# A change to a kernel

A Trainium2 kernel in Tile. Each change is traced through the code before it is run; then its result is given, and at the end why.

## The inputs

From the reference program:

~~~python
D_MODEL = 1024
BATCH = 1
SEQ = 1024
DEPTH = 1
HEAD_DIM = 64
FOX_HEADS = 8
NSA_HEADS = 8
NSA_KV_GROUPS = 2
NSA_REP = NSA_HEADS // NSA_KV_GROUPS
CMP_BLOCK = 32
CMP_STRIDE = 16
CMP_HIDDEN = 256
SLC_BLOCK = 64
SLC_TOPK = 16
WINDOW = 512
Q_BLOCK = 128
REL_BUCKETS = 32
REL_MAX_DIST = 128
D_FF = 4 * D_MODEL
RMS_EPS = 1e-6
NEG_INF = -1e30
FORCED_SCORE = 1e4
SCALE = HEAD_DIM ** -0.5
FOX_W = FOX_HEADS * HEAD_DIM
NSA_W = NSA_HEADS * HEAD_DIM
KV_W = NSA_KV_GROUPS * HEAD_DIM
IN_SPLITS = (FOX_W, FOX_W, FOX_W, FOX_HEADS,
             NSA_W, KV_W, KV_W, KV_W, KV_W, KV_W, KV_W, 3 * NSA_HEADS,
             D_MODEL, D_MODEL)
IN_WIDTH = sum(IN_SPLITS)
kernel_name = "hybrid_fox_nsa_gated_block"
_drawn_inputs = setup_inputs
def setup_inputs(seed: int = 0) -> dict:
    key = jax.random.key(seed)
    ks = jax.random.split(key, 20)
    def w(k, shape, fan_in):
        return jax.random.normal(k, shape, jnp.float32) * fan_in ** -0.5
    def gain(k, shape):
        return 1.0 + 0.05 * jax.random.normal(k, shape, jnp.float32)
    nrm = lambda k, shape: jax.random.normal(k, shape, jnp.float32)
    L = DEPTH
    return {
        "x": nrm(ks[0], (BATCH, SEQ, D_MODEL)),
        "rel_bias_table": 0.5 * nrm(ks[1], (REL_BUCKETS, NSA_HEADS)),
        "g_attn": gain(ks[2], (L, D_MODEL)),
        "w_in": w(ks[3], (L, D_MODEL, IN_WIDTH), D_MODEL),
        "b_forget": 3.0 + 0.5 * nrm(ks[4], (L, FOX_HEADS)),
        "cmp_pe_k": 0.5 * nrm(ks[5], (L, CMP_BLOCK, HEAD_DIM)),
        "cmp_w1_k": w(ks[6], (L, CMP_BLOCK * HEAD_DIM, CMP_HIDDEN), CMP_BLOCK * HEAD_DIM),
        "cmp_w2_k": w(ks[7], (L, CMP_HIDDEN, HEAD_DIM), CMP_HIDDEN),
        "cmp_pe_v": 0.5 * nrm(ks[8], (L, CMP_BLOCK, HEAD_DIM)),
        "cmp_w1_v": w(ks[9], (L, CMP_BLOCK * HEAD_DIM, CMP_HIDDEN), CMP_BLOCK * HEAD_DIM),
        "cmp_w2_v": w(ks[10], (L, CMP_HIDDEN, HEAD_DIM), CMP_HIDDEN),
        "w_br_fox": w(ks[11], (L, FOX_W, D_MODEL), FOX_W),
        "w_br_nsa": w(ks[12], (L, NSA_W, D_MODEL), NSA_W),
        "w_out": w(ks[13], (L, D_MODEL, D_MODEL), D_MODEL),
        "g_mlp": gain(ks[14], (L, D_MODEL)),
        "w_ff1": w(ks[15], (L, D_MODEL, D_FF), D_MODEL),
        "w_ff2": w(ks[16], (L, D_FF, D_MODEL), D_FF),
        "g_final": gain(ks[17], (D_MODEL,)),
    }
def setup_inputs(seed=0):
    import zlib
    import numpy as np
    out = dict(_drawn_inputs(seed))
    spreads = {}
    factors = {'g_attn': 3.498, 'cmp_pe_k': 7.772}
    for name, (base, spread) in spreads.items():
        noise = np.random.default_rng([zlib.crc32(name.encode()), seed]).standard_normal(out[name].shape)
        drawn = base * np.exp(spread * noise) if base else spread * noise
        out[name] = __import__('jax').numpy.asarray(drawn.astype(out[name].dtype))
    for name, factor in factors.items():
        out[name] = (out[name] * factor).astype(out[name].dtype)
    return out
~~~

## The kernel

This version passes the check below. Parts that the changes do not touch are left out, as marked.

~~~python
import math
from contextlib import ExitStack, nullcontext
import numpy as np
import concourse.bass as bass
import concourse.tile as tile
from concourse import mybir
from concourse.masks import make_identity
F32 = mybir.dt.float32
FR = mybir.dt.float32r
BF = mybir.dt.bfloat16
AF = mybir.ActivationFunctionType
OP = mybir.AluOpType
PSUM = bass.MemoryType.PSUM
DRAM = bass.MemoryType.DRAM
P = 128
T = 1024
D = 1024
NT = 8
H = 512
HD = 64
NH = 8
# ... lines 22 to 28 left out
HUGE = 3.0e38
O_FQ, O_FK, O_FV, O_FL = 0, 512, 1024, 1536
O_NQ, O_KC, O_VC, O_KS, O_VS, O_KW, O_VW = 1544, 2056, 2184, 2312, 2440, 2568, 2696
O_NG, O_GA, O_GB = 2824, 2848, 3872
# ... lines 33 to 49 left out
class Steps:
    def __init__(self):
        self.steps, self.late, self.ws = [], [], []
    def add(self, cost, fn, w=None):
        if w is not None:
            self.ws.append((len(self.steps), w))
        self.steps.append((cost, fn))
        if cost:
            for e in self.late:
                e[0] -= cost
            while self.late and self.late[0][0] <= 0:
                _, c, f, w = self.late.pop(0)
                self.add(c, f, w)
    def after(self, wait, cost, fn, w=None):
# ... lines 64 to 68 left out
    def flush(self):
        while self.late:
            _, c, f, w = self.late.pop(0)
            self.add(c, f, w)
def interleave(a, b, lead=1.0):
    ta = sum(c for c, _ in a) or 1
    tb = sum(c for c, _ in b) or 1
    out, i, j, ca, cb = [], 0, 0, 0, 0
    while i < len(a) or j < len(b):
# ... lines 78 to 86 left out
def run(steps):
    for _, f in steps:
# ... lines 89 to 91 left out
class Kernel:
    def __init__(self, ctx, tc, a, out):
        self.ctx, self.tc, self.nc, self.a, self.out = ctx, tc, tc.nc, a, out
        self.w_in = a["w_in"]
        self.wq, self.seq, self.wpos, self.wloaded, self.wdone = [], [], {}, [], []
    def pools(self):
        tc, ctx = self.tc, self.ctx
        self.cp = ctx.enter_context(tc.tile_pool(name="const", bufs=1))
        self.small = ctx.enter_context(tc.tile_pool(name="small", bufs=2))
        self.dp = ctx.enter_context(tc.tile_pool(name="dram", bufs=1, space=DRAM))
        self.ps = ctx.enter_context(tc.tile_pool(name="ps", bufs=1, space=PSUM))
        self.wp = ctx.enter_context(tc.tile_pool(name="wp", bufs=2))
        self.big = ctx.enter_context(tc.tile_pool(name="big", bufs=4))
        self.accs = self.ps.tile([P, H], F32, tag="A", bufs=1, name="accs")
        self.an = 0
    def psS(self, name):
        return self.ps.tile([P, H], F32, tag="S", bufs=3, name=name)
    def psT(self, name):
# ... lines 110 to 113 left out
    def psP(self, name):
        return self.ps.tile([P, H], F32, tag="Pj", bufs=2, name=name)
    def mm(self, *a, **k):
        self.last = self.nc.tensor.matmul(*a, **k)
    def tr(self, *a, **k):
        self.last = self.nc.tensor.transpose(*a, **k)
    def wadd(self, parts, name, shape=(8, P), pool=None, gates=False, now=False):
        self.wq.append((parts, name, shape, pool, gates))
        if now:
            self.place(len(self.wq) - 1)
        return len(self.wq) - 1
    def place(self, w):
        if w not in self.wpos:
            self.wpos[w] = len(self.seq)
            self.seq.append(w)
    def commit(self, st):
        st.flush()
        for _, w in sorted(st.ws):
# ... lines 132 to 138 stand in the diff
            for sl, src in parts:
                self.nc.sync.dma_start(raw if sl is None else raw[:, :, sl], src)
            self.wloaded.append(raw)
    def wsplit(self, n):
        nc = self.nc
        while len(self.wdone) <= min(n, len(self.seq) - 1, self.wcap):
            m = len(self.wdone)
            _, name, shape, pool, gates = self.wq[self.seq[m]]
            raw = self.wloaded[m]
            if gates:
                st = self.wgate
                nc.scalar.copy(st[:, :, 0:32], raw)
                nc.vector.tensor_sub(st[:, :, 32:64], raw, st[:, :, 0:32].bitcast(F32))
                self.wdone.append((st, None))
                continue
            p, t, b = (pool() if callable(pool) else pool) or (self.wp, "w", self.SPL)
            th, tl = (t, t) if callable(pool) else (t + "h", t + "l")
            hi = p.tile([P, *shape], FR, tag=th, bufs=b, name=f"wh_{name}")
            lo = p.tile([P, *shape], FR, tag=tl, bufs=b, name=f"wl_{name}")
            nc.scalar.copy(hi, raw)
            nc.vector.tensor_sub(lo, raw, hi.bitcast(F32))
            self.wdone.append((hi, lo))
# ... lines 161 to 166 stand in the diff
        self.wload(n + 1)
        self.wsplit(n)
        self.wload(n + self.RAW)
        self.wsplit(n + 1)
        self.wload(n + 1 + self.RAW)
        return self.wdone[n]
    def wcols(self, c0, n=P):
        return self.w_in[:, c0:c0 + n].rearrange("(k p) c -> p k c", p=P)
    def idents(self):
        nc, cp = self.nc, self.cp
        self.idn = cp.tile([P, P], F32, name="idn")
        make_identity(nc, self.idn)
        self.zero = cp.tile([P, P], F32, name="zero")
        nc.gpsimd.memset(self.zero, 0.0)
    def consts(self):
        nc, cp, a, tmp = self.nc, self.cp, self.a, self.att
        self.idb = cp.tile([P, P], BF, name="idb")
        nc.vector.tensor_copy(self.idb, self.idn)
        m = tmp.tile([P, 256], F32, tag="ot", bufs=3, name="cmask")[:, 0:P]
        nc.gpsimd.memset(m, 0.0)
        nc.gpsimd.affine_select(out=m, in_=m, compare_op=OP.is_ge, fill=BIG, base=0,
# ... lines 188 to 192 left out
        nc.gpsimd.affine_select(out=self.rv, in_=self.rv, compare_op=OP.is_ge, fill=0.0, base=-31,
                                pattern=[[0, 1]], channel_multiplier=1)
        rows = tmp.tile([32, P], F32, tag="ot", bufs=3, name="rows")
# ... lines 196 to 203 left out
    def rstd(self, xt, junk, name):
# ... lines 205 to 208 left out
        nc.scalar.activation(s, ss, AF.Sqrt, scale=1.0 / D, bias=self.eps)
        v = sp.tile([P, 1], F32, tag="v", name="v_" + name)
        nc.vector.tensor_scalar(v, ss, 1.0 / D, EPS, op0=OP.mult, op1=OP.add)
        return self.newton(s, v, name)
    def newton(self, s, v, name):
# ... lines 214 to 217 left out
        nc.vector.scalar_tensor_tensor(t, y, v, y, OP.mult, OP.mult)
        nc.vector.tensor_scalar(t, t, -0.5, 1.5, op0=OP.mult, op1=OP.add)
# ... lines 220 to 222 left out
    def big_tile(self, name, dtype=FR):
        return self.big.tile([P, 8, H], dtype, tag="big", name=name)
    def norm(self, x, y, g, junk, name):
        r = self.rstd(x, junk, name)
        for c in range(2):
            cs = slice(c * H, c * H + H)
            self.normed = self.nc.vector.scalar_tensor_tensor(y[c], x[:, cs], r, g[c], OP.mult, OP.mult).ins
    def turn_tile(self, y, half, j, name, psf=None):
        nc = self.nc
        hi, lo = self.hT[half]
        def one(c):
            pt = (psf or self.psT)(f"tn_{name}_{c}")
# ... lines 235 to 237 left out
            dh, dl = (t[:, 4 * c:4 * c + 4, j * P:(j + 1) * P] for t in (hi, lo))
            self.turned = [nc.scalar.copy(dh, pv).ins,
                           nc.vector.tensor_sub(dl, pv, dh.bitcast(F32)).ins]
        return [(4 * TR, lambda c=c: one(c)) for c in range(2)]
    def proj(self, st, n, half, name, done, psf=None, parts=1):
# ... lines 243 to 245 left out
        def part(q, i):
            hi, lo = self.wget(n)
            if q == 0 and i == 0:
                box["ps"] = (psf or self.psP)(f"{name}_{half}")
            c = slice(q * w_, q * w_ + w_)
            hh, hl = self.hT[half]
            mm = [(w, h, k) for w, h in ((lo, hh), (hi, hl), (hi, hh)) for k in range(8)]
            for m in range(4 * i, 4 * i + 4):
                w, h, k = mm[m]
                self.mm(box["ps"][:, c], w[:, k, :], h[:, k, c], start=m == 0, stop=m == 23)
            if q == parts - 1 and i == 5:
                done(box["ps"])
# ... lines 258 to 261 left out
    def proj_half(self, st, n, half, name, done, psf=None):
# ... lines 263 to 266 left out
    def phase_a(self, qs):
        nc, tc, x, fp = self.nc, self.tc, self.a["x"], self.att
        self.hT = [(self.big_tile(f"hTh{h}"), self.big_tile(f"hTl{h}")) for h in range(2)]
# ... lines 270 to 283 left out
        for _ in range(self.WARM):
# ... lines 285 to 291 left out
        self.wgate = self.wp.tile([P, 8, P], FR, tag="wh", bufs=self.SPL, name="wh_g")
# ... lines 293 to 301 left out
        def tile_(i, y):
            return self.turn_tile(y, i // 4, i % 4, f"a{i}", None if i else self.psS)
        def split(steps, at):
            tot, c, k, out = sum(c for c, _ in steps), 0.0, 0, [[]]
            for e in steps:
                if k < len(at) and c >= at[k] * tot:
                    k += 1
                    out.append([])
                out[-1].append(e)
                c += e[0]
            return out
# ... lines 313 to 339 left out
    def gates(self, st):
# ... lines 341 to 344 left out
        def mats(half, q, nq):
            w, _ = self.wget(n)
# ... lines 347 to 425 left out
        for half in range(2):
            st[2].after(st[2].wait() + self.BACK * (1 - half), 4 * 60, lambda half=half: ahead(back, half))
    BACK = 7000
    def rel_tables(self):
        nc, fp, a = self.nc, self.att, self.a
        tmp = fp.tile([P, T], F32, tag="P1", bufs=2, name="reltmp")
# ... lines 432 to 443 left out
        u = fp.tile([8, 2048], F32, tag="V", bufs=2, name="u")
# ... lines 445 to 464 left out
    def q_pair(self, st, c0, name, out, bufs, psf=None):
        nc = self.nc
        n = self.wadd([(None, self.wcols(c0))], name)
        def done(half, ps):
            if half == 0:
                out["q"] = [self.att.tile([P, T], FR, tag="Q", bufs=bufs, name=f"Q{name}_{j}") for j in range(2)]
            c = slice(half * H, half * H + H)
            for j, q in enumerate(out["q"]):
                own = slice(64 * j, 64 * j + 64)
                oth = slice(64 - 64 * j, 128 - 64 * j)
                nc.scalar.activation(q[own, c], ps[own], AF.Copy, scale=-SCALE)
                nc.vector.scalar_tensor_tensor(q[oth, c], ps[own], -SCALE, q[own, c].bitcast(F32),
                                               OP.mult, OP.subtract)
        for half in range(2):
            self.proj_half(st, n, half, name, lambda ps, half=half: done(half, ps), psf)
    def k_pair(self, st, parts, name, alloc, late=None):
# ... lines 481 to 483 left out
        def done(half, ps):
            if half == 0:
                box["k"] = alloc()
            c = slice(half * H, half * H + H)
            for j, (kk, ll) in enumerate(box["k"]):
                own = slice(64 * j, 64 * j + 64)
                oth = slice(64 - 64 * j, 128 - 64 * j)
                nc.scalar.copy(kk[own, c], ps[own])
                nc.scalar.copy(kk[oth, c], ps[own])
                nc.vector.tensor_sub(ll[own, c], ps[own], kk[own, c].bitcast(F32))
                nc.gpsimd.tensor_scalar(ll[oth, c], ll[own, c].bitcast(F32), 1.0, 1.0, op0=OP.mult, op1=OP.mult)
        for half in range(2):
# ... lines 496 to 502 left out
    def v_pair(self, st, parts, name, out, bufs, psf=None, pool=None):
# ... lines 504 to 506 left out
        def done(half, ps):
            if half == 0:
                out["v"] = self.att.tile([P, NT, 2, P], FR, tag="V", bufs=bufs, name=f"V{name}")
            vt = self.att.tile([P, H], F32, tag="vt", bufs=self.VT, name=f"vt{name}{half}")
            nc.scalar.copy(vt, ps)
            box[half] = vt
        def turn(half):
# ... lines 514 to 518 left out
            dst = out["v"][:, half * 4:half * 4 + 4]
            nc.scalar.copy(dst[:, :, :, 0:HD], pv)
            nc.vector.tensor_sub(dst[:, :, :, HD:P], pv, dst[:, :, :, 0:HD].bitcast(F32))
        for half in range(2):
# ... lines 523 to 527 left out
    def compress(self, st, c0, w1, w2, pecol, name, last):
# ... lines 529 to 533 left out
        def done(half, ps):
            if half == 0:
                box["eb"] = self.att.tile([P, 2, T], F32, tag="K", bufs=4, name=f"e_{name}")
                box["e"] = box["eb"][:, 0].rearrange("p (g m) -> p g m", g=2)
            pv = ps.rearrange("p (m s) -> p m s", s=2)
            for g in range(2):
                for s in range(2):
                    nc.scalar.copy(box["e"][64 * s:64 * s + 64, g, half * 256:half * 256 + 256],
                                   pv[64 * g:64 * g + 64, :, s])
        def blocks(th):
            raw = box["eb"][:, 1, 0:1008].rearrange("p (t c) -> p t c", t=8)
            for g in range(2):
                src = box["e"][:, g, :]
                nc.vector.tensor_tensor(
                    raw[:, :, g * NC:(g + 1) * NC],
                    ap(src, 8 * th, [src.ap[0], [1, 8], [8, NC]]),
                    self.cols[:, pecol + 8 * th:pecol + 8 * th + 8].unsqueeze(2).to_broadcast([P, 8, NC]), OP.add)
            kt = self.att.tile([P, 2, 8, P], FR, tag="K", bufs=4, name=f"bs_{name}{th}")
            nc.scalar.copy(kt[:, 0, :, 0:126], raw)
            nc.vector.tensor_sub(kt[:, 1, :, 0:126], raw, kt[:, 0, :, 0:126].bitcast(F32))
            box["b", th] = kt
        def mats(r):
            if r == 0:
                box["ph"] = self.psP(f"{name}h")
            bh, bl = box["b", r // 2][:, 0], box["b", r // 2][:, 1]
            wh, wl = self.wget(ns[r])
            i = 0
            for x, w in ((bl, wh), (bh, wl), (bh, wh)):
                for t in range(4):
                    self.mm(box["ph"][0:126, 0:256], x[:, r % 2 * 4 + t, 0:126], w[:, t, :],
# ... lines 564 to 567 left out
            if r == 3:
                sg = self.att.tile([126, 256], F32, tag="c1", bufs=3, name=f"sg_{name}")
                ph = box["ph"][0:126, 0:256]
                nc.scalar.activation(sg, ph, AF.Tanh, scale=0.5)
                nc.vector.tensor_scalar(sg, sg, 0.5, 0.5, op0=OP.mult, op1=OP.add)
                nc.vector.tensor_mul(sg, ph, sg)
                box["sg"] = sg
        def turn():
            pt = self.psP(f"hT_{name}")
# ... lines 577 to 585 left out
        for half in range(2):
            self.proj_half(st, n, half, name, lambda ps, half=half: done(half, ps))
# ... lines 588 to 592 left out
        s1.after(s1.wait() + self.CW[1], 8 * 60, lambda: last(*box["hw"]))
    def compress_kv(self, st, between):
        nc, a, cp = self.nc, self.a, self.cp
        self.kcmp = cp.tile([P, 2, 2, CPAD], FR, name="kcmp")
        self.vcmp = cp.tile([P, 2, P], FR, name="vcmp")
# ... lines 598 to 601 left out
        st[0].add(0, clear)
        def keys(hid, w2s):
            pk = self.psP("kcT")
            for k in range(2):
                self.mm(pk[:, 0:126], w2s[:, k].rearrange("p r d -> p (r d)"), hid[:, k, :],
                                 start=k == 0, stop=k == 1)
            pv = pk[:, 0:126].rearrange("p (g c) -> p g c", g=2)
            nc.scalar.copy(self.kcmp[:, :, 0, 0:NC], pv)
            nc.vector.tensor_sub(self.kcmp[:, :, 1, 0:NC], pv, self.kcmp[:, :, 0, 0:NC].bitcast(F32))
        def values(hid, w2s):
            for g in range(2):
                pw = self.psP(f"vcm{g}")
                for k in range(2):
                    self.mm(pw[0:NC, 0:HD], hid[:, k, g * NC:(g + 1) * NC], w2s[:, k, 0, :],
                                     start=k == 0, stop=k == 1)
                nc.scalar.copy(self.vcmp[0:NC, g, 0:HD], pw[0:NC, 0:HD])
                nc.vector.tensor_sub(self.vcmp[0:NC, g, HD:P], pw[0:NC, 0:HD],
                                     self.vcmp[0:NC, g, 0:HD].bitcast(F32))
                nc.gpsimd.tensor_scalar(self.vcmp[CPAD:P, g], self.vcmp[0:CPAD, g].bitcast(F32), 1.0, 1.0,
                                        op0=OP.mult, op1=OP.mult)
        self.compress(st, O_KC, a["cmp_w1_k"], a["cmp_w2_k"], 0, "kc", keys)
        between()
        self.compress(st, O_VC, a["cmp_w1_v"], a["cmp_w2_v"], 16, "vc", values)
        between()
    def branch_gate(self, st, c0, f, dst):
        nc = self.nc
        n = self.wadd([(None, self.wcols(c0 + f * P))], f"g{c0}_{f}")
        def done(half, ps):
            s = self.att.tile([P, H], F32, tag="vt", bufs=self.VT, name=f"sg{c0}_{f}{half}")
            nc.scalar.activation(s, ps, AF.Tanh, scale=0.5)
            nc.gpsimd.tensor_scalar(s, s, 0.5, 0.5, op0=OP.mult, op1=OP.add)
# ... lines 633 to 638 stand in the diff
        out, c = [], 0
        for j in range(k):
            e = n if j == k - 1 else c + min(H, -(-(n - c) // (k - j) // 64) * 64)
            out.append((c, e))
            c = e
        return out
    def scores(self, steps, qf, kf, i, off, spans, name, done, diag=False):
        nc = self.nc
        n = spans[-1][1]
        mins = {}
        pcs = self.pieces(n)
        def piece(pj):
            c, e = pcs[pj]
            q = qf()[:, i * P:(i + 1) * P]
            kk, ll = kf()
            ps = self.psS(f"s{name}_{pj}")
            last = diag and e == n
            self.mm(ps[:, 0:e - c], q, ll[:, off + c:off + e], start=True, stop=False)
            self.mm(ps[:, 0:e - c], q, kk[:, off + c:off + e], start=False, stop=not last)
            if last:
                self.mm(ps[:, e - c - P:e - c], self.idb, self.maskb, start=False, stop=True)
            for si, (s0, s1, grp, bias, dst) in enumerate(spans):
                lo, hi = max(s0, c), min(s1, e)
                if lo >= hi:
                    continue
                m = self.small.tile([P, 1], F32, tag="m", bufs=12, name=f"m{name}_{pj}{si}")
                nc.vector.tensor_tensor_reduce(
                    out=dst()[:, lo - s0:hi - s0], in0=ps[:, lo - c:hi - c], in1=bias()[:, lo - s0:hi - s0],
                    scale=1.0, scalar=mins.get(grp, HUGE), op0=OP.add, op1=OP.min, accum_out=m)
                mins[grp] = m
            if pj == len(pcs) - 1:
                done(mins)
        for pj, (c, e) in enumerate(pcs):
            steps.append((2 * max(e - c, 256) / 2.4, lambda pj=pj: piece(pj)))
    def softmax(self, p, nm, name, gate=None):
        nc, sp = self.nc, self.small
        den = sp.tile([P, 1], F32, tag="den", bufs=8, name=f"den{name}")
        nc.scalar.activation(p, p, AF.Exp, bias=nm, scale=-1.0, accum_out=den)
        r = sp.tile([P, 1], F32, tag="rd", bufs=8, name=f"rd{name}")
        nc.vector.reciprocal(r, den)
        nc.gpsimd.tensor_scalar(p, p, r, 1.0 if gate is None else gate, op0=OP.mult, op1=OP.mult)
    def turn(self, blocks, dst, name, fold=None):
        nc = self.nc
        pt = self.psT(f"pt{name}")
        for j, b in enumerate(blocks):
            self.tr(pt[:, j * P:(j + 1) * P], b, self.idn)
        n = len(blocks) * P
        th, tl = dst
        if fold is not None:
            up, dn = th[0:HD, fold], th[HD:P, fold]
            nc.scalar.copy(up, pt[0:HD, fold])
            nc.vector.tensor_sub(dn, pt[0:HD, fold], up.bitcast(F32))
            rest = slice(0, fold.start) if fold.start else slice(fold.stop, n)
            if rest.start == rest.stop:
                return
            src, th, tl = pt[:, rest], th[:, rest], tl[:, rest]
        else:
            src = pt[:, 0:n]
        if len(th.shape) == 3:
            src = src.rearrange("p (a b) -> p a b", b=th.shape[2])
        nc.scalar.copy(th, src)
        nc.vector.tensor_sub(tl, src, th.bitcast(F32))
    def finish(self, pa, dst, j, q0, name):
        nc = self.nc
        own = slice(64 * j, 64 * j + 64)
        oth = slice(64 - 64 * j, 128 - 64 * j)
        t = self.att.tile([P, 256], F32, tag="ot", bufs=3, name=f"ot{name}")
        nc.scalar.copy(t[own], pa[oth])
        nc.vector.tensor_add(t[own], pa[own], t[own])
        if dst is not None:
            nc.sync.dma_start(dst[:, q0:q0 + 256], t[own])
            return
        on, c = self.on[q0 // H], slice(q0 % H, q0 % H + 256)
        nc.scalar.copy(on[own, 3, c], t[own])
        nc.vector.tensor_sub(on[own, 7, c], t[own], on[own, 3, c].bitcast(F32))
    def pt_tile(self, name):
        t = self.att.tile([P, 2, H], FR, tag="PT", bufs=3, name=f"PT{name}")
# ... lines 716 to 720 left out
    def pv(self, chunks, acc_name, done):
# ... lines 722 to 751 left out
    def fox_unit(self, h, g, qf, kf, vf):
# ... lines 753 to 761 left out
        for x, i in enumerate((2 * g, 2 * g + 1)):
            n = P * (i + 1)
            nm = f"f{h}_{i}"
            def dst(x=x, nm=nm):
# ... lines 766 to 788 left out
        dst = self.of_d[h * HD:(h + 1) * HD, :]
# ... lines 790 to 800 left out
    def nsa_unit(self, h, g, qf, ksf, kwf, vf):
# ... lines 802 to 852 left out
        pairs = [(lambda t=t: vs(t), lambda t=t: [sb(0, t), sb(1, t)]) for t in range(0, a + 1)]
# ... lines 854 to 890 left out
        dst = self.on_d[h * HD:(h + 1) * HD, :] if h < NH - 1 else None
# ... lines 892 to 895 left out
    def order(self, h):
        return self.gorder4 if h == 4 else self.gorder
    LAT = 2000.0
    def attend(self, units, feed, holds=(), calls={}):
        cum = [0.0]
        for c, _ in feed:
# ... lines 902 to 909 left out
        def rate():
            done, lo, hi = cum[self.fed], 0.0, 1e9
            for t, kind, c in bounds:
                slope = (c - done) / max(t - self.att_ns, 500.0)
                if kind == 0 and c > done:
                    if slope > hi:
                        return hi
                    lo = max(lo, slope)
                elif kind == 1 and c >= done and t > self.att_ns:
                    if slope < lo:
                        return lo
                    hi = min(hi, slope)
            return lo
# ... lines 923 to 925 left out
        def one():
            self.owed -= cum[self.fed + 1] - cum[self.fed]
            self.fed += 1
            while len(trail) > 1 and trail[1][0] <= self.att_ns - self.SLACK:
                trail.pop(0)
            if trail and trail[0][0] <= self.att_ns - self.SLACK:
                with self.tc.issue_after(trail[0][1]):
# ... lines 933 to 935 left out
        def emit(steps):
            for c, f in steps:
# ... lines 938 to 940 left out
                if c:
                    trail.append((self.att_ns, self.last.ins))
                self.owed += c * rate()
                while free() and self.owed >= 0.5 * (cum[self.fed + 1] - cum[self.fed]):
                    one()
        prev, mark = [], 0.0
        for self.unit, (s1, s2, k) in enumerate(units + [([], [], len(feed))]):
            while self.fed < k:
# ... lines 949 to 951 left out
            while prev and free() and self.att_ns + cum[self.fed] - mark < (self.LAT if self.unit > 1 else self.LAT1):
                one()
            both = interleave(s1, prev, self.LEAD)
            at = max([i for i, x in enumerate(both) if any(x is y for y in s1)], default=-1) + 1
            emit(both[:at])
            mark = self.att_ns + cum[self.fed]
            emit(both[at:])
# ... lines 959 to 963 left out
    def attention(self):
# ... lines 965 to 969 left out
        def fox_qkv(st, p):
            out = {}
            def alloc():
                kt = [self.att.tile([P, 2, T], FR, tag="K", bufs=4, name=f"Kf{p}_{j}") for j in range(2)]
                out["k"] = [(x[:, 0], x[:, 1]) for x in kt]
                return out["k"]
            psf = self.psS if len(st) == 4 else None
            self.k_pair(st, [(None, self.wcols(O_FK + p * P))], f"fk{p}", alloc)
            self.q_pair(st, O_FQ + p * P, f"fq{p}", out, 4, psf)
            self.v_pair(st, [(None, self.wcols(O_FV + p * P))], f"fv{p}", out, 2, psf,
                        (lambda: (self.att, "PT", 3)) if psf else None)
            return out
        qs4, f1 = [Steps() for _ in range(4)], Steps()
        self.early = {n: lambda: (self.att, "Q", 4) for n in ("fq0", "fv0")}
        self.gates(qs4)
        pairs = [fox_qkv(qs4, 0)]
        for st in qs4:
            self.commit(st)
        gl = [(O_GA, f, self.ga_d) for f in range(8)] + [(O_GB, f, self.gb_d) for f in range(8)]
        dl, holds = [0], []
        for p in range(1, 4):
            holds.append((len(f1.steps), 8 * (p - 1)))
            pairs.append(fox_qkv((f1,), p))
            f1.flush()
            dl.append(len(f1.steps))
# ... lines 995 to 1000 stand in the diff
        def nsa_k(st, g, late=None):
            out = kvs[g]
            def alloc():
                kst = self.att.tile([P, 2, CPAD + T], FR, tag="KS", bufs=1, name=f"ks{g}")
                kwt = self.att.tile([P, 2, T], FR, tag="KW", bufs=1, name=f"kw{g}")
                for x in range(2):
                    nc.gpsimd.tensor_scalar(kst[:, x, 0:CPAD], self.kcmp[:, g, x, :].bitcast(F32), 1.0, 1.0,
                                            op0=OP.mult, op1=OP.mult)
                out["ks"] = (kst[:, 0], kst[:, 1])
                out["kw"] = (kwt[:, 0], kwt[:, 1])
                return [(kst[:, 0, CPAD:], kst[:, 1, CPAD:]), out["kw"]]
            self.k_pair((st,), two(g, O_KS, O_KW), f"nk{g}", alloc, late)
        def nsa_v(st, g):
            self.v_pair((st,), two(g, O_VS, O_VW), f"nv{g}", kvs[g], 2)
        def nsa_q(st, p):
            out = {}
            self.q_pair((st,), O_NQ + p * P, f"nq{p}", out, 4, None if p else self.psS)
# ... lines 1018 to 1025 left out
        while len(gl) > self.NGATE:
            self.branch_gate((f2,), *gl.pop(0))
# ... lines 1028 to 1041 left out
        while len(gl) > 2:
            self.branch_gate((f2,), *gl.pop(0))
        fa, fb = Steps(), Steps()
        while gl:
            self.branch_gate((fa, fb), *gl.pop(0))
# ... lines 1047 to 1050 left out
        f2.add(0, self.load_of)
        base = len(f2.steps)
        f2.ws += [(base + i, w) for i, w in fb.ws]
        f2.steps += fb.steps
        holds2.append((len(f2.steps), 17))
        f2.add(0, lambda: self.load_on((0, 1)))
        due[28] = len(f2.steps)
        base = len(f2.steps)
        self.branch_fox(f2)
        at = base + self.ON2
        f2.ws = [(i + (i >= at), w) for i, w in f2.ws]
        f2.steps.insert(at, (0, lambda: self.load_on((2,))))
        holds2.append((at, 25))
        self.commit(f2)
# ... lines 1065 to 1070 stand in the diff
                u = self.rel_tables()
            for q, st in enumerate(qs4[2:]):
                if q:
                    with tc.issue_after(self.logs):
                        self.rel_table_y(u)
# ... lines 1076 to 1082 stand in the diff
                for g in self.gorder:
# ... lines 1084 to 1089 stand in the diff
            self.wcmp = np_.tile([P, NH, 120], F32, tag="wcmp", bufs=1, name="wcmp")
            for x in range(8):
                nc.sync.dma_start(self.wcmp[16 * x:16 * x + 16],
                                  ap(self.y_d, 7 - x, [[128, 16], [2048, NH], [1, 120]]))
            run(f0.steps)
            units = []
            for h in range(NH):
                o, j, kv = qs[h // 2], h % 2, kvs[h // 4]
                for g in self.order(h):
                    units.append((*self.nsa_unit(h, g, lambda o=o, j=j: o["q"][j], lambda kv=kv: kv["ks"],
                                                 lambda kv=kv: kv["kw"], lambda kv=kv: kv["v"]),
                                  due[4 * h + self.order(h).index(g)]))
            tail, k = 0.0, len(f2.steps)
            while tail < self.LEAVE:
# ... lines 1104 to 1114 left out
    def load_o(self, tiles, src, js, name):
        nc = self.nc
        for j in js:
            r = slice(0, HD if name == "on" and j == 3 else P)
            for half, t in enumerate(tiles):
                raw = self.att.tile([P, H], F32, tag="vt", bufs=self.VT, name=f"or{name}{half}{j}")
                nc.sync.dma_start(raw[r], src[j * P:j * P + r.stop, half * H:(half + 1) * H])
                nc.scalar.copy(t[r, j], raw[r])
                nc.gpsimd.tensor_sub(t[r, 4 + j], raw[r], t[r, j].bitcast(F32))
# ... lines 1124 to 1127 left out
    def branch(self, st, wa, stage, name, of, done, wide=False):
        nc = self.nc
        for f2 in range(4):
            n = self.wadd([(None, wa[:, f2 * 256:f2 * 256 + 256].rearrange("(k p) c -> p k c", p=P))],
                          f"br{name}{f2}", shape=(4, 256))
            for fx in range(2):
                for half in range(2):
                    f = 2 * f2 + fx
                    box = {}
                    def part(i, f=f, fx=fx, half=half, n=n, box=box):
                        hi, lo = self.wget(n)
                        if i == 0:
                            box["sg"] = stage(f, half)
                            psf = self.psS if wide and (2 * f + half) % 5 > 1 else self.psP
                            box["ps"] = psf(f"br{name}{f}{half}")
                        o = of()[half]
                        mm = [(w, k + d) for ks in ((0, 1, 2), (3,)) for w, d in ((lo, 0), (hi, 4), (hi, 0))
                              for k in ks]
                        for m in range(6 * i, 6 * i + 6):
                            w, k = mm[m]
                            self.mm(box["ps"], w[:, k % 4, fx * P:(fx + 1) * P], o[:, k],
                                             start=m == 0, stop=m == 11)
                        if i == 1:
                            done(f, half, box["ps"], box["sg"])
                    for i in range(2):
                        st.add(6 * MM, lambda i=i, part=part: part(i), n)
    def branch_fox(self, st):
        nc = self.nc
        def done(f, half, ps, sg):
            nc.vector.tensor_mul(sg, ps, sg)
            nc.sync.dma_start(self.ga_d[f * P:(f + 1) * P, half * H:(half + 1) * H], sg)
        box = {}
        def stage(f, half):
            if f < self.FST:
                sg = self.att.tile([P, H], F32, tag="vt", bufs=self.VT, name=f"msf{f}{half}")
            else:
                if not box:
                    box["t"] = self.att.tile([P, 4, H], F32, tag="V", bufs=2, name="msf")
# ... lines 1166 to 1168 left out
        self.branch(st, self.a["w_br_fox"], stage, "f", lambda: self.of, done)
    def load_of(self):
        self.of = [self.big_tile(f"of{half}") for half in range(2)]
        self.load_o(self.of, self.of_d, range(4), "of")
    def merge(self):
# ... lines 1174 to 1182 left out
        def done(f, half, ps, sg):
            sg, pf = sg
            nc.vector.tensor_mul(sg, ps, sg)
            nc.vector.tensor_add(sg, sg, pf)
            if mrg[half] is None:
                mrg[half] = (hx_tile(f"mh{half}") if half else self.big_tile("mh0"), hx_tile(f"ml{half}"))
            th, tl = (t[:, f] for t in mrg[half])
            nc.scalar.copy(th, sg)
            nc.vector.tensor_sub(tl, sg, th.bitcast(F32))
# ... lines 1192 to 1216 left out
        def wpart(acc, xx, w, k0, t, first, last):
            hi, lo = self.wget(w)
# ... lines 1219 to 1230 left out
                junk = dest("t1" if th else "b11", j, self.big_tile, whole=True)
# ... lines 1232 to 1236 left out
        def wout(r):
# ... lines 1238 to 1240 left out
            def part(n, i):
                u, ch = blocks[n]
                mine = [x for x in range(8) if blocks[x][1] == ch]
                first, last = n == mine[0], n == mine[-1]
                if first:
                    wide = (i < 2, ch == 1, ch == 0)[r]
                    acc[ch, i] = (self.psS if wide else self.psP)(f"wo{r}{ch}{i}")
                th, j = divmod(i, 4)
                wpart(acc[ch, i], mrg[th], wo[r, u, ch], 2 * u, slice(j * P, j * P + P), first, last)
                if last:
                    x1_done(i, ch, acc[ch, i])
# ... lines 1252 to 1259 left out
        V = self.hv = {}
# ... lines 1261 to 1270 left out
        def split(key, j, src, alloc):
            hi, lo = dest(key, j, alloc)
            nc.scalar.copy(hi, src)
            self.tlast = nc.vector.tensor_sub(lo, src, hi.bitcast(F32)).ins
        def first_half(j, c):
            pv = turned(ys[j], c, f"m{j}")
            hi, lo = dest("b21" if c else "b11", j, self.big_tile)
# ... lines 1278 to 1284 left out
        def second_half(j, c):
            pv = turned(ys[4 + j], c, f"m{4 + j}")
            t1 = q(odd[:, j % 2])
            if c == 0:
                nc.vector.tensor_sub(t1, pv, bf[j][:, 0:4, :])
                split("t1", j, t1, self.big_tile)
                return
            two = xp.tile([P, 2, H], F32, tag="o", name=f"bt_{j}")
            b22, t2 = q(two[:, 0]), q(two[:, 1])
            nc.scalar.copy(b22, pv)
            nc.vector.tensor_sub(t2, b22, t1)
            split("t2", j, t2, self.big_tile)
            nc.vector.tensor_sub(t1, t2, bf[j][:, 0:4, :])
            split("t3", j, t1, hx_tile)
            nc.vector.tensor_sub(t2, bf[j][:, 4:8, :], t2)
            rest.append(lambda: (split("b22", j, b22, hx_tile), split("t4", j, t2, hx_tile)))
# ... lines 1301 to 1325 left out
        done, self.defer = self.defer, None
# ... lines 1327 to 1339 left out
    LEADU = 4
    NU = NFF // 2
    FIRST = (("a11", "b11", "X"), ("a12", "b21", "W"), ("s2", "t2", "X"), ("s1", "t1", "Z"),
             ("s3", "t3", "X"), ("s4", "b22", "Z"), ("a22", "t4", "X"))
    GROUPS = (("a11", "a12"), ("s2", "s1"), ("s3", "s4"), ("a22",))
    GROUP_OF = (0, 0, 1, 1, 2, 2, 3)
    def ff1_prepare(self):
        self.hid_d = self.dp.tile([self.NU, 7, P, H], F32, name="hid_d")
        self.raw1, self.wop, self.uns = {}, {}, {}
# ... lines 1349 to 1358 left out
    def wsplit1(self, u, g):
# ... lines 1360 to 1362 left out
        keys = self.GROUPS[g]
        n = 4 * len(keys)
        if g == 0:
            src = self.raw_half(u, 0)
        elif g == 3:
            src = self.raw_half(u, 1)[:, 4:8]
        else:
            src = self.wsum(u)[g - 1]
        hi = self.wp.tile([P, n, P], FR, tag="wh", bufs=self.SPL, name=f"w1h{u}{g}")
        lo = self.wp.tile([P, n, P], FR, tag="wl", bufs=self.SPL, name=f"w1l{u}{g}")
        nc.scalar.copy(hi, src)
        nc.vector.tensor_sub(lo, src, hi.bitcast(F32))
        self.wop[u, g] = {k: (hi[:, 4 * i:4 * i + 4], lo[:, 4 * i:4 * i + 4]) for i, k in enumerate(keys)}
    def wsum(self, u):
        if u not in self.uns or "sums" not in self.uns[u]:
            e = self.nc.gpsimd if u > 1 else self.nc.vector
            a, b = self.raw_half(u, 0), self.raw_half(u, 1)
            p, q = (self.wp.tile([P, 8, P], F32, tag="wr", bufs=self.RAW, name=f"ss{x}_{u}") for x in range(2))
            with self.tc.issue_after(self.tlast) if u == 1 else nullcontext():
                e.tensor_add(p[:, 4:8], b[:, 0:4], b[:, 4:8])
                e.tensor_sub(p[:, 0:4], p[:, 4:8], a[:, 0:4])
                e.tensor_sub(q[:, 0:4], a[:, 0:4], b[:, 0:4])
                e.tensor_sub(q[:, 4:8], a[:, 4:8], p[:, 0:4])
            self.uns.setdefault(u, {})["sums"] = p, q
        return self.uns[u]["sums"]
    def ff1(self, u, i):
        wk, hk, bank = self.FIRST[i]
        U = self.uns.setdefault(u, {})
        def part(x):
            self.wsplit1(u, self.GROUP_OF[i])
            wh, wl = self.wop[u, self.GROUP_OF[i]][wk]
            h = self.hv[hk]
            fresh = x == 0 and i in (0, 1, 3)
            if fresh:
                alloc = {(2, 1): self.psX, (3, 0): self.psT, (3, 1): self.psT}
                U[bank] = alloc.get((u, i), self.psS if bank == "X" else self.psP)(f"f{bank}{u}{i}")
            w, hh = ((wl, h[:, 0:4]), (wh, h[:, 4:8]), (wh, h[:, 0:4]))[x]
            last = x == 2 and i in (1, 5, 6)
            for k in range(4):
                self.mm(U[bank], w[:, k, :], hh[:, k, :], start=fresh and k == 0, stop=last and k == 3,
                        skip_group_check=True)
            if x == 2:
                if self.defer is None:
                    self.ff1_done(u, i)
                else:
                    self.defer[u, i] = lambda: self.ff1_done(u, i)
# ... lines 1409 to 1412 left out
    def ff1_done(self, u, i):
        nc, fp, U = self.nc, self.o4, self.uns[u]
        def hq(n):
            both = ("h11", "h21"), ("h22", "s1"), ("s2", "s4"), ("s3", "h12")
            x, y = next(x for x in both if n in x)
            for v, w in both if u == self.NU - 1 else ((x, y),):
                if v + w not in U:
                    U[v + w] = fp.tile([P, 2, H], F32, tag="o", name=f"{v}{w}_{u}")
# ... lines 1421 to 1424 left out
        def act(c, src=None):
            nc.scalar.activation(c, c if src is None else src, AF.Relu)
            nc.scalar.activation(c, c, AF.Square)
        def add(n, bank):
            self.added = nc.vector.tensor_add(U[n], U[bank], U[n]).ins
            act(U[n])
# ... lines 1431 to 1454 left out
    def hidden(self):
        order = [(u, i) for u in range(self.LEADU) for i in range(2, 7)]
        order += [(u, i) for u in range(self.LEADU, self.NU) for i in range(7)]
        need = [(u, self.GROUP_OF[i]) for u, i in order]
        gs = [g for n, g in enumerate(need) if n == 0 or need[n - 1] != g]
        for n, (u, i) in enumerate(order):
            at = gs.index(need[n])
# ... lines 1462 to 1468 left out
    SECOND = (("h11", "w11", "X", (0, 0)), ("s1", "t1", "Z", (1, 1)), ("s2", "t2", "X", (0, 1)),
              ("s3", "t3", "X", (1, 1)), ("h22", "t4", "X", (1, 0)), ("s4", "w22", "Z", (0, 1)),
              ("h12", "w21", "W", (0, 0)))
    G = 4
    def output(self):
# ... lines 1474 to 1477 left out
        W, ops, banks, box = {}, {}, {}, {"n": 0}
        def quadrant(c, k):
            x, y = int(k[1]) - 1, int(k[2]) - 1
            src = a["w_ff2"][c * G * 256:(c + 1) * G * 256, y * H:(y + 1) * H]
# ... lines 1482 to 1506 left out
        def operand(name, parts):
# ... lines 1508 to 1510 left out
            for q in range(G // 2):
                s = slice(2 * q, 2 * q + 2)
                src = parts(q)
# ... lines 1514 to 1533 left out
        def product(n):
            c, i = todo[n]
            so, to = ops.pop(n)
            _, _, bank, (th, ch) = self.SECOND[i]
            mine, other = (two, one) if c % 2 else (one, two)
            sets = other if bank == "Z" else mine
            end = c == nch - 1
            for j in range(4):
                t = slice(j * P, j * P + P)
                fresh = i in (0, 1, 6)
                if fresh:
                    banks[bank, j] = sets[j](f"o{bank}{c}{j}")
                very = end and i == 6 and j == 3
                for c0, c1 in ((0, 256), (256, H)) if very else ((0, H),):
                    ps = banks[bank, j] if c0 == 0 else self.psT("olast")
                    ps = ps[:, 0:c1 - c0]
                    m = 0
                    for x, y in ((1, 0), (0, 1), (0, 0)):
                        for u in range(G):
                            self.mm(ps, so[:, x, u, t], to[:, y, u, c0:c1], start=fresh and m == 0,
                                    stop=i in (4, 5, 6) and m == 3 * G - 1, skip_group_check=True)
                            m += 1
                    x = self.x1[4 * th + j]
                    cs = slice(ch * H + c0, ch * H + c1)
                    with self.tc.high_priority(offset=self.PRIO if very else 0):
                        nc.vector.tensor_add(x[:, cs], ps, x[:, cs])
                        if very:
                            tail(x, cs)
                if end and i == 5 and j == 3:
                    tail(self.x1[3], slice(H, D))
                elif end and i == 4:
                    self.last_norm(4 + j)
                elif end and i == 6 and not very:
                    self.last_norm(j)
# ... lines 1568 to 1595 left out
            x = self.wp.tile([P, D], F32, tag=tag, bufs=self.RAW if tag == "wr" else self.SPL, name=f"x2_{i}")
# ... lines 1597 to 1662 left out
~~~

## The check

Each version is built for the chip and then run in the instruction-level simulator with its race detector on. The run must end, and the outputs must be finite and agree with the reference within bounds. A version can fail by a data race, a semaphore race, a deadlock, NaN or inf, wrong values, a read of memory that it has not written, or a refusal by the build. The simulator fills memory that was never written with NaN and refuses most reads of bytes that still belong to an earlier tile. Tile gives a tile its slot at its first write; tiles of one tag take their slots in the order in which the code first writes them, while other ready work may be reordered; a deadlock over slots is found when the kernel is built.

## Change 1, to the kernel above

~~~diff
--- before.py
+++ after.py
@@ -132,7 +132,7 @@
             self.place(w)
         return st.steps
     def wload(self, n):
-        while len(self.wloaded) <= min(n, len(self.seq) - 1):
+        while len(self.wloaded) <= min(n, len(self.seq) - 1, self.lcap):
             parts, name, shape, _, gates = self.wq[self.seq[len(self.wloaded)]]
             p, t, b = self.early.get(name, lambda: (self.wp, "wr", self.RAW))()
             raw = p.tile([P, 8, 32] if gates else [P, *shape], F32, tag=t, bufs=b, name=f"wr_{name}")
@@ -161,6 +161,7 @@
     RAW, SPL = 2, 3
     early = {}
     wcap = 3
+    lcap = 1 << 30
     VT, VTN = 2, 3
     def wget(self, w):
         n = self.wpos[w]
@@ -633,6 +634,145 @@
             nc.sync.dma_start(dst[f * P:(f + 1) * P, half * H:(half + 1) * H], s)
         for half in range(2):
             self.proj(st[half % len(st)], n, half, f"g{c0}_{f}", lambda ps, half=half: done(half, ps))
+    SEVEN = 5
+    LEADG = 4
+    def gate_seven(self, gp, pairs):
+        nc, tc = self.nc, self.tc
+        NP = len(pairs)
+        raw, wop, sums, banks, outs = {}, {}, {}, {}, {}
+        (h0, l0), (h1, l1) = self.hT
+        V = {"b11": (h0[:, 0:4], l0[:, 0:4]), "b21": (h0[:, 4:8], l0[:, 4:8]), "b22": (h1[:, 4:8], l1[:, 4:8])}
+        four = lambda n: gp.tile([P, 2, H], F32, tag="b", bufs=6, name=n)
+        def raw_tile(u, x):
+            if u < NP and (u, x) not in raw:
+                c0, f, _ = pairs[u][x]
+                if x == 0 and u < 2:
+                    t = self.wp.tile([P, 8, P], F32, tag="wr", bufs=self.RAW, name=f"wr7_{u}{x}")
+                else:
+                    t = gp.tile([P, 8, P], F32, tag="r", bufs=4, name=f"wr7_{u}{x}")
+                nc.sync.dma_start(t, self.wcols(c0 + f * P))
+                raw[u, x] = t
+            return raw.get((u, x))
+        def wsum(u):
+            if u not in sums:
+                a, b = raw_tile(u, 0), raw_tile(u, 1)
+                p, q = (self.wp.tile([P, 8, P], F32, tag="wr", bufs=self.RAW, name=f"s7{x}_{u}") for x in range(2))
+                e = nc.gpsimd
+                e.tensor_add(p[:, 4:8], b[:, 0:4], b[:, 4:8])
+                e.tensor_sub(p[:, 0:4], p[:, 4:8], a[:, 0:4])
+                e.tensor_sub(q[:, 0:4], a[:, 0:4], b[:, 0:4])
+                e.tensor_sub(q[:, 4:8], a[:, 4:8], p[:, 0:4])
+                sums[u] = p, q
+            return sums[u]
+        def wsplit(u, g):
+            if (u, g) in wop:
+                return
+            keys = self.GROUPS[g]
+            n = 4 * len(keys)
+            src = raw_tile(u, 0) if g == 0 else raw_tile(u, 1)[:, 4:8] if g == 3 else wsum(u)[g - 1]
+            hi = self.wp.tile([P, n, P], FR, tag="wh", bufs=self.SPL, name=f"w7h{u}{g}")
+            lo = self.wp.tile([P, n, P], FR, tag="wl", bufs=self.SPL, name=f"w7l{u}{g}")
+            nc.scalar.copy(hi, src)
+            nc.vector.tensor_sub(lo, src, hi.bitcast(F32))
+            wop[u, g] = {k: (hi[:, 4 * i:4 * i + 4], lo[:, 4 * i:4 * i + 4]) for i, k in enumerate(keys)}
+        def operands():
+            for k in ("t2", "t1", "t3", "t4"):
+                t = gp.tile([P, 8, H], FR, tag=k, name=f"g{k}")
+                V[k] = t[:, 0:4], t[:, 4:8]
+            add, sub = nc.vector.tensor_add, nc.vector.tensor_sub
+            f = lambda t, s: t[:, s].bitcast(F32)
+            def split(k, x, src):
+                hi, lo = (t[:, 2 * x:2 * x + 2] for t in V[k])
+                nc.scalar.copy(hi, src)
+                sub(lo, src, hi.bitcast(F32))
+            B = {}
+            for x in range(2):
+                s, z = slice(2 * x, 2 * x + 2), slice(2 * x + 4, 2 * x + 6)
+                b11, t1 = (V["t4"][y][:, s].bitcast(F32) for y in range(2))
+                t2 = four(f"gt2f{x}")
+                B[x] = b11, t1, t2
+                add(b11, f(h0, s), f(l0, s))
+                add(t1, f(h1, s), f(l1, s))
+                sub(t1, t1, b11)
+                add(t2, f(h1, z), f(l1, z))
+                sub(t2, t2, t1)
+                split("t2", x, t2)
+            for x in range(2):
+                split("t1", x, B[x][1])
+            for x in range(2):
+                b11, t1, t2 = B[x]
+                sub(b11, t2, b11)
+                split("t3", x, b11)
+            for x in range(2):
+                z = slice(2 * x + 4, 2 * x + 6)
+                t4 = B[x][1]
+                add(t4, f(h0, z), f(l0, z))
+                sub(t4, t4, B[x][2])
+                split("t4", x, t4)
+        def done(u, i):
+            U, O = banks[u], outs.setdefault(u, {})
+            def tile_(n):
+                if n not in O:
+                    x, y = next(p for p in (("h11", "h21"), ("h22", "h12")) if n in p)
+                    t = four(f"{x}g{u}")
+                    O[x], O[y] = t[:, 0], t[:, 1]
+                return O[n]
+            def sig(n, src=None):
+                t = tile_(n)
+                nc.scalar.activation(t, t if src is None else src, AF.Tanh, scale=0.5)
+                nc.gpsimd.tensor_scalar(t, t, 0.5, 0.5, op0=OP.mult, op1=OP.add)
+                half, (_, f, dst) = int(n[1]) - 1, pairs[u][int(n[2]) - 1]
+                nc.sync.dma_start(dst[f * P:(f + 1) * P, half * H:(half + 1) * H], t)
+            if i in (0, 2, 3):
+                n, b = {0: ("h11", "X"), 2: ("h21", "X"), 3: ("h22", "Z")}[i]
+                nc.scalar.copy(tile_(n), U[b])
+            elif i < 6:
+                n, b = {1: ("h11", "W"), 4: ("h22", "X"), 5: ("h21", "Z")}[i]
+                nc.vector.tensor_add(O[n], U[b], O[n])
+                sig(n)
+            else:
+                sig("h12", U["X"])
+        def product(u, i):
+            wk, hk, bank = self.FIRST[i]
+            U = banks.setdefault(u, {})
+            fresh = i in (0, 1, 3)
+            def part(x):
+                wsplit(u, self.GROUP_OF[i])
+                wh, wl = wop[u, self.GROUP_OF[i]][wk]
+                hh, hl = V[hk]
+                if fresh and x == 0:
+                    U[bank] = (self.psT if (u, i) == (3, 0) else self.psS if bank == "X" else self.psP)(f"g{bank}{u}{i}")
+                w, h = ((wl, hh), (wh, hl), (wh, hh))[x]
+                for k in range(4):
+                    self.mm(U[bank], w[:, k, :], h[:, k, :], start=fresh and x + k == 0,
+                            stop=x == 2 and k == 3 and i in (1, 5, 6), skip_group_check=True)
+                if x == 2:
+                    done(u, i)
+            return [lambda x=x: part(x) for x in range(3)]
+        for u in range(2):
+            raw_tile(u, 0)
+        order = [(u, i) for u in range(self.LEADG) for i in (0, 1)]
+        order += [(u, i) for u in range(self.LEADG) for i in range(2, 7)]
+        order += [(u, i) for u in range(self.LEADG, NP) for i in range(7)]
+        need = [(u, self.GROUP_OF[i]) for u, i in order]
+        gs = [g for n, g in enumerate(need) if n == 0 or need[n - 1] != g]
+        self.early["nk0"] = lambda: (gp, "r", 4)
+        for n, (u, i) in enumerate(order):
+            at = gs.index(need[n])
+            for v, g in gs[at:at + 2]:
+                wsplit(v, g)
+            for v, g in gs[at:at + 5]:
+                raw_tile(v, 0 if g == 0 else 1)
+            for x, f in enumerate(product(u, i)):
+                with tc.issue_after(self.last.ins) if n > 0 else nullcontext():
+                    f()
+            if n == 0:
+                operands()
+            if n == len(order) - 3:
+                self.lcap = self.wcap = 1 << 30
+                self.wload(self.nfox)
+                self.wsplit(self.nfox)
+                self.wload(self.nfox + 1)
     @staticmethod
     def pieces(n):
         k = -(-n // H)
@@ -995,6 +1135,8 @@
         holds.append((len(f1.steps), 24))
         self.compress_kv((f1,), lambda: self.branch_gate((f1,), *gl.pop(0)))
         self.commit(f1)
+        self.nfox = len(self.seq)
+        pairs7 = [(gl.pop(0), gl.pop(0)) for _ in range(self.SEVEN)]
         f0, f2, kvs, qs = Steps(), Steps(), [{}, {}], []
         two = lambda g, c0, c1: [(slice(0, HD), self.wcols(c0 + g * HD, HD)),
                                  (slice(HD, P), self.wcols(c1 + g * HD, HD))]
@@ -1065,6 +1207,7 @@
         self.commit(f2)
         with tc.tile_pool(name="fox", bufs=2) as fp:
             self.att = fp
+            self.lcap = self.nfox - 1
             self.phase_a([st.steps for st in qs4])
             self.make_diag(fp, 1, (0,))
             with tc.issue_after(self.turned[1]), tc.issue_after(self.last.ins):
@@ -1076,7 +1219,7 @@
                 for n, (_, f) in enumerate(st.steps):
                     with tc.issue_after(self.last.ins) if n else nullcontext():
                         f()
-                self.wcap = 1 << 30
+                self.wcap = self.nfox - 1
             units = []
             for h in range(NH):
                 o, j = pairs[h // 2], h % 2
@@ -1084,6 +1227,8 @@
                     units.append((*self.fox_unit(h, g, lambda o=o, j=j: o["q"][j], lambda o=o, j=j: o["k"][j],
                                                  lambda o=o: o["v"]), dl[h // 2]))
             self.attend(units, f1.steps, holds)
+        with tc.tile_pool(name="seven", bufs=1) as gp:
+            self.gate_seven(gp, pairs7)
         with tc.tile_pool(name="nsa", bufs=2) as np_:
             self.att, self.VT = np_, self.VTN
             self.make_diag(np_, 1, (0, 2))
~~~

### Trace

**Step 1. The hunks in order.**
- `wload` gains a bound `self.lcap`. It touches the raw weight tiles of tag "wr" in `self.wp`.
- A class value `lcap = 1 << 30` appears beside `RAW, SPL = 2, 3`.
- `SEVEN`, `LEADG` and `gate_seven` are added. They touch pool "seven" (tags "b" 6, "r" 4, t1 to t4), `wp` tags "wr", "wh" and "wl", PSUM tags S, T and Pj, `hT`, and the DRAM gate tensors.
- `attention` records `self.nfox` and takes ten gate columns out of `gl` as five pairs.
- `self.lcap = self.nfox - 1` is set before `phase_a`.
- `wcap` becomes `nfox - 1` instead of unlimited.
- `gate_seven` runs between the fox and nsa pools.

**Step 2. The load caps.** Can a fox weight be starved? `nfox = len(self.seq)` is taken after `commit(f1)`, so the fox entries are 0 to nfox-1. Both caps admit index nfox-1, and the last fox `wget` leaves `len(wdone) == nfox`. In `gate_seven` the caps are lifted, then `wload(nfox)`, `wsplit(nfox)` and `wload(nfox + 1)` each extend by one entry. Which name sits at index nfox depends on lines left out. If it is "nk0", its raw goes to tag "r"; otherwise it goes to "wr". No entry is skipped either way.

**Step 3. The algebra.** With a = W of column block 0 and b = W of block 1, `wsum` gives p[4:8] = a21 + a22 = s1, p[0:4] = s1 - a11 = s2, q[0:4] = a11 - a21 = s3, and q[4:8] = a12 - s2 = s4. `GROUPS` lists ("s2","s1") and ("s3","s4"), the same order. In `operands`, t1 = b12 - b11, t2 = b22 - t1, t3 = t2 - b11 = b22 - b12, and t4 = b21 - t2.

Bank X runs p1, p1+s2t2, +s3t3, +a22t4. Bank Z runs s1t1, then +s4b22. "h11" gets X+W. "h21" is the copy of X after i=2 plus Z after i=5, which is block 0, half 1. "h22" is Z after i=3 plus X after i=4. "h12" is X after i=6. `half = int(n[1]) - 1` and pair index `int(n[2]) - 1` agree with all four. The values are right.

**Step 4. Scratch in the t4 tile.** Do b11 and t1, kept in t4's two halves, get overwritten early? For each x, b11 is last read in the t3 loop, and t1's last use as t1 is `split("t1", ...)` before that. The t4 loop then writes `B[x][1]`, the lo half; `split` copies it to hi and subtracts in place. The subtraction reads each element where it writes it. gt2f is a separate tile and is read before its release. This closes on the loop order.

**Step 5. PSUM.** X for u=0,1,2 takes the three S slots and u=3 takes T through `(u, i) == (3, 0)`. W and Z alternate on two Pj slots. Each W is read in `done(u,1)` before later use, and X of u=4 comes after X of u=0 is finished at i=6. The middle reads of X precede the next matmul without start into the same tile, an access that Tile orders. Each open group has its own bank, so no `start` clears another's bits, the rule of the Trainium skill's PSUM page. GpSimd touches only `t`, in SBUF.

**Step 6. Tag "b".** First writes run h11g0, gt2f0, gt2f1, h11g1, h11g2, h11g3: six tiles. The seventh is h22g0 at (0,3). h11g0 lives until (0,5), but gt2f0 and gt2f1 have ended with `operands`, and slots come from a free pool. Five result tiles live at most through u=0, so six suffice.

**Step 7. Tag "wr", the first trips.** The lines are:

`if x == 0 and u < 2: t = self.wp.tile(..., tag="wr", bufs=self.RAW, ...)`

`for u in range(2): raw_tile(u, 0)`

With `RAW = 2`, wr7_00 and wr7_10 fill both slots. When does either leave? `gs` begins (0,0), (1,0), (2,0), (3,0), (0,1), (0,2), (0,3), (1,1).

At n=0 the splits are (0,0) and (1,0), and the raws in "r" are (2,0), (3,0) and (0,1). At n=2 the split is (2,0). At n=4 it is (3,0). At n=6 `at` is 3, so `gs[3:5]` calls `wsplit(0, 1)`, whose source is `wsum(0)[0]`.

`wsum(0)` has a = wr7_00 and b = raw(0,1), and allocates `p, q` with `tag="wr", bufs=self.RAW`. The first write is `e.tensor_add(p[:, 4:8], b[:, 0:4], b[:, 4:8])`. It needs a "wr" slot.

**Step 8. Who can release one?** wr7_00 is still read by `e.tensor_sub(p[:, 0:4], p[:, 4:8], a[:, 0:4])`, by q[0:4] = a - b, and by `e.tensor_sub(q[:, 4:8], a[:, 4:8], p[:, 0:4])`. The first of these reads p[4:8], so it must follow the add that is waiting. A tile's release depends on all its accessors, so wr7_00 cannot leave before p is written.

wr7_10 is read by `wsum(1)`, first reached through gs entry (1,1). That call writes the next p and q of this tag, which come after p and q of u=0 in code order. So wr7_10 cannot leave either.

**Step 9. Is there a way out?** Could other ready work be moved ahead? `wsum(1)` itself needs two "wr" slots, and tiles of one tag are first written in code order, so it cannot overtake. Could earlier fox weights matter? They only release slots, which the two raws then take. Even a third slot would hold p but leave q without one, since q also reads a while wr7_10 stays. Four slots would be needed. The printed `RAW, SPL = 2, 3` gives two; whether a left-out line rebinds `RAW` is not shown. The printed `wload(n + self.RAW)` fits a depth of two.

**Step 10. The remaining places.** Tag "r" holds (2,0), (3,0), (0,1) and then (1,1), four tiles. (2,1) comes after (0,1) is finished with by u=0 group 3, so this ring moves. "wh" and "wl" have three slots against two splits ahead plus the current one. The pool takes 24 + 16 + 64 = 104 KiB, beside 64 for "big" and 32 for `wp`. The constants are partly unseen, so the space total cannot be formed.

**Step 11. Weighing.** The arithmetic, banks, scratch reuse and caps hold. The one fault is the cycle at n=6: p of u=0 waits for a slot of "wr", both slots are held by the raws of u=0 and u=1, and their last readers come behind p. It needs no particular timing and should show when the kernel is built. A space refusal is only possible. The forecast is a deadlock over slots.

Verdict before the run: it deadlocks (chance of passing: 8 in 100).

### Result

The version deadlocked.

~~~text
DeadlockException: Deadlock detected!
Tile wr7_21_4288 (needed by I-4289, InstDMACopy from kernel.py::653) is waiting for a slot of tag 'r' of pool 'seven' (bufs=4); all of that tag's slots are held by wr7_01_4022, wr7_11_4176, wr7_20_4018, wr7_30_4020.
Tile s70_0_4166 (needed by I-4168, InstTensorTensor from kernel.py::661) is waiting for a slot of tag 'wr' of pool 'wp' (bufs=2); all of that tag's slots are held by wr7_00_4006, wr7_10_4008.
If the tiles on a line above must be live at the same time, raise bufs= for their tag or give some of them another tag.
  line 1804, in kernel: with tile.TileContext(nc, schedule_with_timeline_sim=True) as tc:
~~~

## Trying a fix

Steps 7 to 9 found it: s70_0_4166, the first p, waits at I-4168 for the two "wr" slots of wr7_00_4006 and wr7_10_4008. The wr7_21_4288 line follows: wr7_01_4022 awaits that same sum. Computing q inside a and moving wr7_10 leaves p one slot.

~~~diff
--- before.py
+++ after.py
@@ -647,5 +647,5 @@
             if u < NP and (u, x) not in raw:
                 c0, f, _ = pairs[u][x]
-                if x == 0 and u < 2:
+                if x == 0 and u < 1:
                     t = self.wp.tile([P, 8, P], F32, tag="wr", bufs=self.RAW, name=f"wr7_{u}{x}")
                 else:
@@ -657,11 +657,11 @@
             if u not in sums:
                 a, b = raw_tile(u, 0), raw_tile(u, 1)
-                p, q = (self.wp.tile([P, 8, P], F32, tag="wr", bufs=self.RAW, name=f"s7{x}_{u}") for x in range(2))
+                p = self.wp.tile([P, 8, P], F32, tag="wr", bufs=self.RAW, name=f"s7_{u}")
                 e = nc.gpsimd
                 e.tensor_add(p[:, 4:8], b[:, 0:4], b[:, 4:8])
                 e.tensor_sub(p[:, 0:4], p[:, 4:8], a[:, 0:4])
-                e.tensor_sub(q[:, 0:4], a[:, 0:4], b[:, 0:4])
-                e.tensor_sub(q[:, 4:8], a[:, 4:8], p[:, 0:4])
-                sums[u] = p, q
+                e.tensor_sub(a[:, 0:4], a[:, 0:4], b[:, 0:4])
+                e.tensor_sub(a[:, 4:8], a[:, 4:8], p[:, 0:4])
+                sums[u] = p, a
             return sums[u]
         def wsplit(u, g):
~~~

Group 0 is split before `wsum` overwrites a, and a11's last other use precedes its overwrite. Tag "r" opens with wr7_10, wr7_20, wr7_30 and wr7_01; wr7_11 follows split (0,3), wr7_21 follows split (1,2), and neither split needs the waiting tile. No slot is added, so space stays the same. A hidden space refusal, or a fault resting on left-out lines, remains the main risk; a pass is likelier. Chance of passing: 77 in 100.

The patched version was refused by the build.

~~~text
DOES NOT COMPILE: [INTERNAL_ERROR] [NCC_INLA001] Unhandled exception with message: === BIR verification failed ===
Reason: Instruction output is consumed by FP32r matmult I-4288 but is not rounded to FP32r
Instruction: I-4044
Opcode: TensorTensor
Instruction Source: (TensorTensor: I-4044)Source Kernel "kernel:"File "kernel.py",line 694
Output index: 0
Argument AP:
Access Pattern: [[4096,128],[1,1024]]
Offset: 0
Memory Location: {gt4_4042}@SB<0,210912>(128x16384)#Internal DebugInfo: <gt4_4042||[128, 8, 512]>
[cut]
~~~

### A second try, on top of the first

The first deadlock is gone: this build got as far as verification, where a fault that it hid shows. I-4044 writes gt4_4042 at offset 0, 1024 elements per partition: the first `add(b11, ...)`, two blocks of H = 512, through `bitcast(F32)`. Matmul I-4288 reads that tile as FP32r, and the verifier refuses the unrounded writer although `split("t4", ...)` later overwrites those bytes. The message is cut after its first frames. The t1 scratch in t4's other half makes the same slip. A repair must keep both out of FR tiles without rounding them. Tag "b" is F32; handling each x wholly in one loop needs three of its six slots at a time, beside h11g0, while the separate loops would hold six.

~~~diff
--- before.py
+++ after.py
@@ -686,10 +686,7 @@
                 nc.scalar.copy(hi, src)
                 sub(lo, src, hi.bitcast(F32))
-            B = {}
             for x in range(2):
                 s, z = slice(2 * x, 2 * x + 2), slice(2 * x + 4, 2 * x + 6)
-                b11, t1 = (V["t4"][y][:, s].bitcast(F32) for y in range(2))
-                t2 = four(f"gt2f{x}")
-                B[x] = b11, t1, t2
+                b11, t1, t2 = four(f"gb11f{x}"), four(f"gt1f{x}"), four(f"gt2f{x}")
                 add(b11, f(h0, s), f(l0, s))
                 add(t1, f(h1, s), f(l1, s))
@@ -698,16 +695,10 @@
                 sub(t2, t2, t1)
                 split("t2", x, t2)
-            for x in range(2):
-                split("t1", x, B[x][1])
-            for x in range(2):
-                b11, t1, t2 = B[x]
+                split("t1", x, t1)
                 sub(b11, t2, b11)
                 split("t3", x, b11)
-            for x in range(2):
-                z = slice(2 * x + 4, 2 * x + 6)
-                t4 = B[x][1]
-                add(t4, f(h0, z), f(l0, z))
-                sub(t4, t4, B[x][2])
-                split("t4", x, t4)
+                add(t1, f(h0, z), f(l0, z))
+                sub(t1, t1, t2)
+                split("t4", x, t1)
         def done(u, i):
             U, O = banks[u], outs.setdefault(u, {})
~~~

Every writer of t1 to t4 is now `split`, whose outputs are FR. The formulas are unchanged. In tag "b", h11g0 and three scratch tiles of x=0 leave two slots; the last of x=1 waits for x=0, whose work needs no later tile, so the ring moves and no space is added. A further verifier refusal, or values and races never yet run, remain possible; the printed arithmetic favours a pass. Chance of passing: 77 in 100.

The patched version passed the check.

The pass confirms both mends together: the slot cycle and the FP32r refusal are gone, and outputs agree; the patched version was not run on a chip. The patch cures both faults. It gives up `wr7_10`'s place in `wp`, so that load now needs a slot of pool "seven", and x=1's last scratch tile waits for x=0. The forecasts of the trace and of the first try both missed the rounding fault, which stood in printed lines, not in left-out ones; no space refusal came.

## Why change 1 failed

Two rules of Tile decide the deadlock: a tile is released only after all its accessors, and tiles of one tag are first written in code order, the second as stated with the check. Before the change the gate columns went through `branch_gate`: each raw was read only by its split, so no sum waited in the ring of its own source.

The hidden fault has another rule, shown by the second message: what a `TensorTensor` writes and a matmul consumes as FP32r must be written rounded to it. The refusal came although a rounding copy later replaces those bytes, so scratch written through `bitcast(F32)` belongs in a tile that no such matmul reads.

On a chip. The build stops while the instructions are being ordered, so no program exists and nothing reaches a chip.

The trace in hindsight. The forecast of a deadlock over slots was right, and steps 7 and 8 decided it.

Step 11's "The one fault" is false: a second was hidden behind the deadlock. For the same reason step 11 is wrong to count scratch reuse among what holds. Step 4 shows only that the scratch values are not overwritten early; its placement in the t4 tile was refused by the verifier.

Step 10 is false in "two splits ahead plus the current one": `for v, g in gs[at:at + 2]` covers the current group and one ahead. Its "this ring moves" holds for "r" taken alone; in this run "r" stopped too, behind the stuck sums. Step 5's "GpSimd touches only `t`" leaves out `e = nc.gpsimd` in `wsum`, which works in SBUF too, so its conclusion about PSUM stands.

Steps 2, 9 and 10 leaned on left-out lines. The message settles `RAW` with bufs=2. The patched version adds no slot and passes, so space suffices, and its outputs bear out the algebra.

To carry over. When a change puts derived tiles in the same tag as the raw tiles they are computed from, count the slots at the first write of the derived tile, including prefetched raws whose last readers come after it. When scratch borrows a matmul operand's tile, check also that every writer of that tile rounds as the matmul requires.
